# A change to a kernel

A Trainium2 kernel in raw Bass. Each change is traced through the code before it is run; then its result is given, and at the end why.

## The inputs

From the reference program:

~~~python
D_MODEL = 1024
BATCH = 1
SEQ = 512
DEPTH = 2
GRID_W = 64
CTX_LEN = 256
HEAD_DIM = 64
SCALE = HEAD_DIM ** -0.5
ROPE_HALF = HEAD_DIM // 2
ROPE_FREQS = HEAD_DIM // 4
ROPE_THETA = 10000.0
Q_BLOCK = 128
A_HEADS = 8
A_KV_HEADS = 2
B_HEADS = 8
B_KV_HEADS = 2
WINDOW = 128
C_HEADS = 8
NA_ROWS = 8
NA_COLS = 16
D_HEADS = 8
DECAY_LORA = 64
ICLR_LORA = 64
GATE_LORA = 128
GN_EPS = 64e-5
RMS_EPS = 1e-6
NEG_INF = -1e30
FFN_HIDDEN = -(-8 * D_MODEL // (3 * 256)) * 256
A_Q = A_HEADS * HEAD_DIM
A_KV = A_KV_HEADS * HEAD_DIM
B_Q = B_HEADS * HEAD_DIM
B_KV = B_KV_HEADS * HEAD_DIM
C_W = C_HEADS * HEAD_DIM
D_W = D_HEADS * HEAD_DIM
EVEN_WIDTHS = (A_Q, A_KV, A_KV, B_Q, B_KV, B_KV)
EVEN_IN = A_Q + 2 * A_KV + B_Q + 2 * B_KV
EVEN_MIX = A_Q + B_Q
D_SHIFT_W = 3 * D_W + DECAY_LORA + ICLR_LORA + GATE_LORA
ODD_IN = 3 * C_W + D_SHIFT_W
ODD_MIX = C_W + D_W
N_EVEN = (DEPTH + 1) // 2
N_ODD = DEPTH // 2
_first_inputs = first_inputs
_narrow_inputs = first_inputs
N_MOD = 6
def setup_inputs(seed=0):
    out = dict(first_inputs(seed))
    for name, value in second_inputs(seed + 1).items():
        if name != "x":
            out[name + "_2"] = value
    return out
def setup_inputs(seed=0):
    import zlib
    import numpy as np
    out = dict(_drawn_inputs(seed))
    spreads = {}
    factors = {'rpb_c': 3.354, 'ln_x_b': 2.758, 'norm_g_2': 3.632, 'ssd_conv_b_2': 7.589, 'ssd_d_2': 8.0}
    for name, (base, spread) in spreads.items():
        noise = np.random.default_rng([zlib.crc32(name.encode()), seed]).standard_normal(out[name].shape)
        drawn = base * np.exp(spread * noise) if base else spread * noise
        out[name] = jnp.asarray(drawn.astype(out[name].dtype))
    for name, factor in factors.items():
        out[name] = (out[name] * factor).astype(out[name].dtype)
    return out
~~~

## The kernel

This version passes the check below. Parts that the changes do not touch are left out, as marked.

~~~python
from contextlib import ExitStack, contextmanager
from dataclasses import dataclass
import numpy as np
import concourse.bass as bass
from concourse import mybir
F32 = mybir.dt.float32
F32R = mybir.dt.float32r
ALU = mybir.AluOpType
ACT = mybir.ActivationFunctionType
AX = mybir.AxisListType.X
P = 128
D = 1024
KD = D // P
CTX = 256
MOD_GROUPS = 4
LAT = 512
# ... lines 17 to 19 left out
HD = 64
# ... lines 21 to 32 left out
    def sb(name, shape, dt=F32):
        return ctx.enter_context(nc.sbuf_tensor(f"{name}_{nc.next_id()}", shape, dt))
# ... lines 35 to 40 left out
        self.hi, self.lo = sb(f"{name}_hi", shape, F32R), sb(f"{name}_lo", shape, F32R)
# ... lines 42 to 53 left out
        self.hi, self.lo = hi, lo
# ... lines 55 to 68 left out
class Phase:
# ... lines 70 to 92 left out
    def tiles(self):
# ... lines 94 to 98 left out
    def lo(self):
# ... lines 100 to 126 left out
        self.lo = 0 if self.both else CTX
# ... lines 128 to 144 left out
def stream(nc, xT, ones, lay, h, hidden, phases, norms, source=None, taps=None, mu=None):
    phases = planned(phases)
    kinds = {p.kind for p in phases}
    lo = lay.lo
# ... lines 149 to 160 left out
    with ExitStack() as ctx:
        sb, ps = memory(nc, ctx)
# ... lines 163 to 180 left out
        with stage(nc, *names) as (block, *sems):
# ... lines 182 to 204 left out
            def _(pe):
                def pass_over(p, s, j, spans, ks):
                    a, cols = acc[2 * s + j], slice(j * P, (j + 1) * P)
# ... lines 208 to 248 left out
            def _(act):
                def split_hi(p, i, s, tiles=(0, 1)):
                    if not (type(i) is int and p.g0 + i < 2):
                        act.wait_ge(S["tile_ready"], 2 * i + (2 * p.g0 - 2))
                    for j in tiles:
                        cols = slice(j * P, (j + 1) * P)
                        act.wait_ge(w_landed[j], i * 16 + (16 * p.g0 + 16))
                        nc.scalar.copy(ws[s].hi[:, 0:p.KT, cols], staged[:, 0:p.KT, cols]).then_inc(S["w_hi"], 1)
                def prepare(p, i, j, r):
# ... lines 258 to 265 left out
                    for b, _, t0, tn in lay.streams:
                        c = lay.column(t0)
                        into, src = h.hi[:, bass.ds(kt, 1), c:c + tn], xT[:, bass.ds(kt, 1), t0:t0 + tn]
                        if norms[r][4] and t0 == CTX:
                            into = into.rearrange("p o (c r) -> p (o r) c", c=64)
# ... lines 271 to 287 left out
                def finish(p, i, s):
# ... lines 289 to 303 left out
                    if USED[p.kind] == "in_used":
                        for j in range(p.tiles):
# ... lines 306 to 311 left out
                            for b, _, t0, tn in p.streams:
                                into = gate[j][:, t0:t0 + tn]
                                if p.kind != "store":
                                    into = z[j][:, Z0[t0]:Z0[t0] + tn]
# ... lines 316 to 350 left out
            def _(dve):
                taps_chain = Chain(dve, S["tap_done"], CONV_TAPS - 1)
                def split_lo(p, i, s, tiles=(0, 1)):
                    for j in tiles:
                        cols = slice(j * P, (j + 1) * P)
                        dve.wait_ge(S["w_hi"], 2 * i + (2 * p.g0 + j + 1))
                        nc.vector.tensor_tensor(ws[s].lo[:, 0:p.KT, cols], staged[:, 0:p.KT, cols],
                                                ws[s].hi[:, 0:p.KT, cols].bitcast(F32), ALU.subtract).then_inc(S["w_ready"], 1)
                def prepare(i, j, r):
                    kt = 2 * i + j
                    dve.wait_ge(S["h_hi"], 2 * i + (KD * r + j + 1))
                    for b, _, t0, tn in lay.streams:
                        c = lay.column(t0)
                        into, hi, src = (t[:, bass.ds(kt, 1), a:a + tn] for t, a in ((h.lo, c), (h.hi, c), (xT, t0)))
                        if norms[r][4] and t0 == CTX:
                            into, hi = (t.rearrange("p o (c r) -> p (o r) c", c=64) for t in (into, hi))
# ... lines 367 to 377 left out
                def inverse(p):
                    dve.wait_ge(S["std_ready"], p.stats + 1)
                    for _, _, t0, tn in lay.streams:
                        into, src = rstd[:, t0:t0 + tn], square[0][:, t0:t0 + tn]
                        if norms[p.stats][4] and t0 == CTX:
                            into = into.rearrange("p (c r) -> p r c", c=64)
# ... lines 384 to 387 left out
                def scaled(p, s, j, into, sem, amount):
# ... lines 389 to 392 left out
                def finish(p, i, s):
# ... lines 394 to 425 left out
                    if USED[p.kind] == "in_used":
# ... lines 427 to 433 left out
                        for j in range(2):
# ... lines 435 to 450 left out
                            if p.kind == "shift":
# ... lines 452 to 457 left out
                                nc.vector.scalar_tensor_tensor(out=summed[j][:], in0=summed[j][:], scalar=0.5, in1=z[j][:, 1:W - 1],
                                                               op0=ALU.mult, op1=ALU.subtract).then_inc(S["centred"], 1)
# ... lines 460 to 476 left out
                if source is not None:
                    for k in range(0, KD, 2):
                        dve.wait_ge(S["x_hi"], k // 2 + 1)
                        nc.vector.tensor_tensor(hidden.lo[:, k:k + 2, :], h.lo[:, k:k + 2, 0:TOK - lo].bitcast(F32),
                                                hidden.hi[:, k:k + 2, :].bitcast(F32), ALU.subtract).then_inc(S["x_ready"], 2)
# ... lines 482 to 498 left out
            def _(pool):
# ... lines 500 to 509 left out
                def store(p, i, s):
                    for j in range(p.tiles):
                        rows = p.dram[bass.ds(i * (p.tiles * P) + (p.rows + j * P if p.kind == "store" else j * P), p.kept), :]
                        if p.kind == "store":
                            pool.wait_ge(S["in_biased"], 2 * i + (p.used0 + (2 if p.single else j + 1)))
                            pool.dma_start(rows[:, p.lo:TOK], gate[j][0:p.kept, p.lo:TOK]).then_inc(stored[j], 16)
                        else:
# ... lines 517 to 521 left out
                            pool.dma_start(rows[:, CTX:TOK], final[j][:, CTX + MARGIN:CTX + MARGIN + LAT]).then_inc(stored[j], 16)
# ... lines 523 to 545 left out
def load_tokens(nc, xT, ident, parts):
    jobs = [(src, t, c0 + t) for src, c0 in parts for t in range(0, src.shape[0], P)]
    with ExitStack() as ctx:
        sb, ps = memory(nc, ctx)
        rows = [sb(f"rows{i}", [P, D]) for i in range(len(jobs))]
        turned = [ps(f"turned{i}", [P, 4, P]) for i in range(4)]
        with stage(nc, "rows_ready", "turned_ready", "turned_used") as (
# ... lines 553 to 558 left out
            def _(pe):
                pe.wait_ge(rows_ready, 16 * len(jobs))
                for i in range(len(jobs)):
                    for g in range(2):
# ... lines 563 to 565 left out
                        for k in range(4):
                            tr = nc.tensor.transpose(turned[n % 4][:, k, :], rows[i][:, (4 * g + k) * P:(4 * g + k + 1) * P],
                                                     ident[:])
                        tr.then_inc(turned_ready, 1)
# ... lines 570 to 576 left out
def opening(nc, tables, ident, packs, conds, tokens, xT, w, b_cols, modT):
# ... lines 578 to 580 left out
    with ExitStack() as ctx:
        sb, ps = memory(nc, ctx)
# ... lines 583 to 593 left out
        with stage(nc, *names) as (block, *sems):
# ... lines 595 to 607 left out
            def _(pe):
# ... lines 609 to 622 left out
                def turn_tokens(i):
                    pe.wait_ge(S[f"rows_loaded{i}"], 16)
                    for g in range(2):
# ... lines 626 to 628 left out
                        for k in range(4):
                            tr = nc.tensor.transpose(turned[n % 4][:, k, :], rows[i][:, (4 * g + k) * P:(4 * g + k + 1) * P], ident[:])
                        tr.then_inc(S["turned_ready"], 1)
# ... lines 632 to 643 left out
                for s in range(n_mod):
                    tr = nc.tensor.transpose(columns[:, s, :], mod_rows[:, s, :], ident[:])
                tr.then_inc(S["columns_ready"], 1)
# ... lines 647 to 655 left out
            def _(pool):
# ... lines 657 to 661 left out
                for dst, src in tables[1:]:
                    pool.dma_start(dst[:], src).then_inc(S["tables_loaded"], 16)
# ... lines 664 to 689 left out
        sb, ps = memory(nc, ctx)
# ... lines 691 to 713 left out
def rms_scale(nc, xT, ones, gain):
    with ExitStack() as ctx:
        sb, ps = memory(nc, ctx)
# ... lines 717 to 720 left out
        with stage(nc, "squared_even", "squared_odd", "eps_set", "summed", "std_ready", "rstd_ready") as (
                block, squared_even, squared_odd, eps_set, summed, std_ready, rstd_ready):
            @block.scalar
            def _(act):
# ... lines 725 to 728 left out
                nc.scalar.activation(std[:], total[:], ACT.Sqrt, bias=eps[:, 0:1], scale=1.0 / D).then_inc(std_ready, 1)
# ... lines 730 to 746 left out
def store_tokens(nc, xT, ident, out):
    with ExitStack() as ctx:
        sb, ps = memory(nc, ctx)
        rows = [sb(f"rows{i}", [P, D]) for i in range(LAT // P)]
        turned = [ps(f"turned{i}", [P, 4, P]) for i in range(4)]
        with stage(nc, "turned_ready", "turned_used", "stored") as (block, turned_ready, turned_used, stored):
            @block.tensor
            def _(pe):
                for n in range(2 * LAT // P):
# ... lines 756 to 758 left out
                    for k in range(4):
                        tr = nc.tensor.transpose(turned[n % 4][:, k, :], xT[:, n % 2 * 4 + k, c:c + P], ident[:])
                    tr.then_inc(turned_ready, 1)
# ... lines 762 to 768 left out
            def _(sp):
# ... lines 770 to 772 left out
                sp.wait_ge(stored, 16 * LAT // P)
def rope(nc, ident, src, dst, jobs, block_ones, swap_table, gains, cos_table, sin_table):
# ... lines 775 to 778 left out
    with ExitStack() as ctx:
        sb, ps = memory(nc, ctx)
# ... lines 781 to 786 left out
        scale = ps("scale", [P, 1024])
# ... lines 788 to 790 left out
        with stage(nc, *names) as (block, *sems):
# ... lines 792 to 842 left out
            def _(act):
                act.wait_ge(S["eps_set"], 1)
                for i, n in enumerate(normed):
# ... lines 846 to 852 left out
                    nc.scalar.activation(std[:], sums[:], ACT.Sqrt, bias=eps[:, 0:1], scale=1.0 / HD).then_inc(S["std_ready"], 1)
# ... lines 854 to 859 left out
            def _(dve):
# ... lines 861 to 886 left out
                def finish(n):
                    if jobs[n][1] >= 0:
                        dve.wait_ge(S["scale_ready"], normed.index(n) + 1)
                        dve.wait_ge(S["joined"], n + 1)
                        nc.vector.tensor_tensor(turned[n % SLOTS][:], turned[n % SLOTS][:], scale[:, 0:TOK], ALU.mult).then_inc(S["ready"], 1)
# ... lines 892 to 899 left out
            def _(pool):
                for n, (row, g) in enumerate(jobs):
# ... lines 902 to 905 left out
                    pool.dma_start(dst[row:row + P, :], turned[n % SLOTS][:]).then_inc(stored[n % SLOTS], 16)
# ... lines 907 to 918 left out
def whole_tile(i, biased=False):
    return QueryTile(CTX + P * i, ((0, 0, 512), (512, 512, 256)), tuple(range(6)), (), i if biased else -1)
def context_tile(i):
    return QueryTile(P * i, ((0, 0, CTX),), (0, 1))
def window_tile(i):
    a, b = max(0, i - 1), min(4, i + 2)
    n = P * (b - a)
    context = ((n, 0, CTX),) if n == CTX else ((n, 0, P), (n + P, P, P))
    edges = (((0, 0),) if i > 0 else ()) + (((n - P, 1),) if i < 3 else ())
    return QueryTile(CTX + P * i, ((0, CTX + P * a, n),) + context, tuple(range(2 + a, 2 + b)) + (0, 1), edges)
TILES_CTX = [context_tile(i) for i in range(CTX // P)]
TILES_WHOLE = TILES_CTX + [whole_tile(i) for i in range(LAT // P)]
TILES_WINDOW = TILES_CTX + [window_tile(i) for i in range(LAT // P)]
TILES_NEAR = [whole_tile(i, True) for i in range(LAT // P)]
def attention(nc, ident, heads, qk, q_row, k_row, per_kv, v, v_row, mix, mix_row, tiles, edge=None, sinks=None, near=None, beside=None, tables=()):
    QT = len(tiles)
    N = heads * QT
    lo = min(t.q0 for t in tiles)
    lat0 = [t.q0 for t in tiles].index(CTX)
    M0 = beside[3] if beside else 0
    MN = (6 * D - M0) // heads
    MG = MN // MOD_GROUPS
    with ExitStack() as ctx:
        sb, ps = memory(nc, ctx)
        q_raw, k_raw = ([sb(f"{n}{s}", [P, TOK]) for s in range(2)] for n in ("q_raw", "k_raw"))
# ... lines 944 to 953 stand in the diff
        raw = [ps(f"raw{s}", [P, 1024]) for s in range(2)]
        probsT_ps = ps("probsT_ps", [P, 1024])
        out_ps = ps("out_ps", [P, 512])
        aux = ps("aux", [P, 512])
        mod_ps = aux[:, 256:256 + MG]
        if beside:
            w_mod, cond, mod_rows, _ = beside
            w_mod = w_mod.rearrange("(k p) n -> p k n", p=P)
# ... lines 962 to 973 stand in the diff
            KV = heads // per_kv
            def adjusts(q):
                t = tiles[q]
                return (1 if sinks is not None else 0) + len(t.edges) + (1 if t.biased >= 0 else 0)
            per_head = sum(adjusts(q) for q in range(QT))
            def adjusted_by(n):
# ... lines 980 to 985 stand in the diff
            @block.sync
            def _(sp):
                def load_kv(g):
                    s = g % 2
                    after(sp, k_ready, g - 1)
                    after(sp, v_turned, 2 * (g - 1))
                    for half in range(2):
                        sp.dma_start(k_raw[s][HD * half:HD * half + HD, :], qk[k_row + g * HD:k_row + (g + 1) * HD, :]
                                     ).then_inc(kv_loaded[s], 16)
                    sp.dma_start(vT[s][:], v[v_row + g * HD:v_row + (g + 1) * HD, :]).then_inc(kv_loaded[s], 16)
                def load_q(h):
                    s = h % 2
                    after(sp, q_ready, h - 1)
                    for half in range(2):
                        sp.dma_start(q_raw[s][HD * half:HD * half + HD, lo:TOK], qk[q_row + h * HD:q_row + (h + 1) * HD, lo:TOK]
                                     ).then_inc(q_loaded[s], 16)
                    if near is not None:
                        after(sp, adjusted, (h - 1) * per_head)
                        for r in range(2):
                            sp.dma_start(bias[s][HD * r:HD * r + HD, :, :], near[h, :, 1 - r:15 - r, :]).then_inc(bias_loaded[s], 16)
                def load_w(h):
                    after(sp, mod_ready, h - 1)
                    sp.dma_start(wbuf[h % 2][:], w_mod[:, :, M0 + h * MN:M0 + (h + 1) * MN]).then_inc(w_loaded[h % 2], 16)
                for h in range(heads):
# ... lines 1010 to 1014 left out
                    if h + 1 < heads:
                        if (h + 1) % per_kv == 0:
                            load_kv((h + 1) // per_kv)
                        load_q(h + 1)
                    if beside:
                        load_w(h)
            @block.tensor
            def _(pe):
                def score(n):
                    h, q = divmod(n, QT)
                    s, g, t, b = h % 2, h // per_kv, tiles[q], raw[n % 2]
                    if q == 0:
                        pe.wait_ge(q_ready, h + 1)
                        pe.wait_ge(k_ready, g + 1)
                    after(pe, exp_ready, n - 1)
                    for c, key, size in t.pieces:
                        nc.tensor.matmul(b[:, c:c + size], q2[s][:, t.q0:t.q0 + P], k_hi[g % 2][:, key:key + size], start=True, stop=False)
                        mm = nc.tensor.matmul(b[:, c:c + size], q2[s][:, t.q0:t.q0 + P], k_lo[g % 2][:, key:key + size],
                                              start=False, stop=True)
                    mm.then_inc(raw_ready, 1)
# ... lines 1035 to 1044 stand in the diff
                        pe.wait_ge(kv_loaded[s], 48 * (g // 2 + 1))
                        if beside:
                            after(pe, mod_copied, g * per_kv)
                    else:
                        pe.wait_ge(v_ready, 2 * g + 1)
                    for k in ks:
                        tr = nc.tensor.transpose(aux[:, (k % 4) * HD:(k % 4 + 1) * HD], vT[s][:, k * P:(k + 1) * P], ident[0:HD, 0:HD])
                    tr.then_inc(v_turned, 1)
                def modulate(h, ks):
                    s = h % 2
                    if 0 in ks:
                        pe.wait_ge(w_loaded[s], 16 * (h // 2 + 1))
                        pe.wait_ge(v_ready, 2 * (h // per_kv) + 2)
                        after(pe, mod_copied, h)
                    for k in ks:
                        for j in range(MOD_GROUPS):
                            mm = nc.tensor.matmul(mod_ps[32 * j:32 * j + 32], cond[:, k, :], wbuf[s][:, k, j * MG:(j + 1) * MG],
# ... lines 1062 to 1085 stand in the diff
                    if lat0 and q == 1:
                        context_values(h)
                    elif q >= QT - 3 - (1 if lat0 else 0) and q < QT - (1 if lat0 else 0):
                        latent_values(h, q - (QT - 3 - (1 if lat0 else 0)))
                score(0)
                score(1)
                for n in range(N):
                    h, q = divmod(n, QT)
                    if n + 2 < N:
                        score(n + 2)
                    if h:
                        values(h - 1, q)
                    turn(n)
                    if h % per_kv == 0 and q < 2:
                        turn_v(h // per_kv, q)
                    if beside and lat0 and q == QT - 1:
                        modulate(h, range(KD))
                    if beside and not lat0 and q >= 2:
                        modulate(h, range(4) if q == 2 else range(4, KD))
                for q in range(QT):
                    values(heads - 1, q)
            @block.vector
            def _(dve):
                def split_k(g):
                    s = g % 2
                    dve.wait_ge(k_hi_ready, g + 1)
                    nc.vector.tensor_tensor(k_lo[s][:], k_raw[s][:], k_hi[s][:].bitcast(F32), ALU.subtract).then_inc(k_ready, 1)
                def split_q(h):
                    s, low = h % 2, slice(HD, P)
                    dve.wait_ge(q_hi, h + 1)
                    nc.vector.scalar_tensor_tensor(out=q2[s][low, lo:TOK], in0=q_raw[s][low, lo:TOK], scalar=HD ** -0.5,
                                                   in1=q2[s][low, lo:TOK].bitcast(F32), op0=ALU.mult, op1=ALU.subtract
                                                   ).then_inc(q_ready, 1)
                def top(n):
                    h, q = divmod(n, QT)
                    t, b = tiles[q], raw[n % 2]
                    dve.wait_ge(raw_ready, n + 1)
                    if sinks is not None:
                        nc.vector.tensor_copy(b[:, t.width:t.width + 1], sinks[:, h:h + 1]).then_inc(adjusted, 1)
                    for c, side in t.edges:
                        nc.vector.tensor_tensor(b[:, c:c + P], b[:, c:c + P], edge[:, side, :], ALU.add).then_inc(adjusted, 1)
                    if t.biased >= 0:
                        if q == 0:
                            dve.wait_ge(bias_loaded[h % 2], 32 * (h // 2 + 1))
                        r = 6 - 2 * t.biased
                        nc.vector.tensor_tensor(b[:, CTX:TOK], b[:, CTX:TOK], bias[h % 2][:, r:r + 8, :].rearrange("p a b -> p (a b)"),
                                                ALU.add).then_inc(adjusted, 1)
                    if adjusts(q):
                        dve.wait_ge(adjusted, adjusted_by(n))
                    nc.vector.tensor_reduce(ntop[n % 2][:], b[:, 0:width(q)], AX, ALU.max, negate=True).then_inc(top_ready, 1)
                def scale(n):
                    p = n % 2
                    dve.wait_ge(exp_ready, n + 1)
                    nc.vector.reciprocal(share[p][:], total[p][:]).then_inc(share_ready, 1)
# ... lines 1140 to 1145 stand in the diff
                    nc.vector.tensor_copy(mod_row[h % 2][:], mod_ps).then_inc(mod_copied, 1)
                split_k(0)
                split_q(0)
                if tables:
# ... lines 1150 to 1166 stand in the diff
            def _(act):
                def cast_k(g):
                    s = g % 2
                    act.wait_ge(kv_loaded[s], 48 * (g // 2 + 1))
                    after(act, raw_ready, (g - 1) * per_kv * QT)
                    nc.scalar.copy(k_hi[s][:], k_raw[s][:]).then_inc(k_hi_ready, 1)
                def cast_q(h):
                    s = h % 2
                    act.wait_ge(q_loaded[s], 32 * (h // 2 + 1))
                    after(act, raw_ready, (h - 1) * QT)
                    nc.scalar.mul(q2[s][:, lo:TOK], q_raw[s][:, lo:TOK], HD ** -0.5).then_inc(q_hi, 1)
                def copy_v(g, part):
                    ks = (slice(0, 4), slice(4, 6))[part]
# ... lines 1180 to 1190 stand in the diff
                                         ).then_inc(exp_ready, 1)
# ... lines 1192 to 1210 stand in the diff
                    if m == 0:
                        after(act, stored[s], 16 * (h // 2))
                    nc.scalar.copy(outT[s][:, t0:t0 + tn], out_ps[0:HD, 0:tn]).then_inc(out_copied, 1)
                def finish(h, q):
                    if lat0 and q == 1:
                        copy_out(h, 0, 0, CTX)
                    if q == QT - (2 if lat0 else 1):
                        copy_out(h, 1 if lat0 else 0, CTX, LAT)
                cast_k(0)
                cast_q(0)
                exponent(0)
                for n in range(N):
                    h, q = divmod(n, QT)
                    if q == QT - 3 and h + 1 < heads:
                        if (h + 1) % per_kv == 0:
                            cast_k((h + 1) // per_kv)
                        cast_q(h + 1)
                    if n + 1 < N:
# ... lines 1229 to 1232 left out
                    if h % per_kv == 0 and q < 2:
                        copy_v(h // per_kv, q)
                for q in range(QT):
                    finish(heads - 1, q)
            @block.gpsimd
            def _(pool):
# ... lines 1239 to 1243 left out
                def store_out(h):
                    pool.wait_ge(out_copied, (h + 1) * (2 if lat0 else 1))
                    pool.dma_start(mix[mix_row + h * HD:mix_row + (h + 1) * HD, lo:TOK], outT[h % 2][:, lo:TOK]).then_inc(stored[h % 2], 16)
# ... lines 1247 to 1258 left out
def even_mixer(nc, ident, proj, rot, mix, block_ones, swap, gains, cos, sin, edge, sinks, beside=(None, None)):
    rope(nc, ident, proj, rot, [job for m in range(5) for job in ((m * P, m), (768 + m * P, -1))], block_ones, swap, gains, cos, sin)
    attention(nc, ident, 8, rot, 0, 512, 4, proj, 640, mix, 0, TILES_WHOLE, beside=beside[0])
    attention(nc, ident, 8, rot, 768, 1280, 4, proj, 1408, mix, 512, TILES_WINDOW, edge=edge[0], sinks=sinks[0], beside=beside[1],
              tables=(edge, sinks))
RW = 512
CH = 64
NCH = TOK // CH
def rwkv_features(nc, ident, mixed, w2, a2, g2, cols, block_ones, reset_table, arrays, dec, bonus, gate, beside):
# ... lines 1268 to 1276 left out
    with ExitStack() as ctx:
        sb, ps = memory(nc, ctx)
# ... lines 1279 to 1295 left out
        with stage(nc, "lora_loaded", "lora_ready", "loaded0", "loaded1", "keys_loaded0", "keys_loaded1", "keys_loaded2", "keys_loaded3", "reset_loaded", "kk_in", "kk_squared",
# ... lines 1297 to 1308 left out
            def after(eng, sem, count):
                if count > 0:
                    eng.wait_ge(sem, count)
# ... lines 1312 to 1400 left out
            def _(act):
# ... lines 1402 to 1417 left out
                def exponents(m, d):
# ... lines 1419 to 1422 left out
                    nc.scalar.activation(alpha[d][:], alpha[d][:], ACT.Exp, scale=-RATE).then_inc(exps[d], 1)
# ... lines 1424 to 1432 left out
                for m in range(TILES):
# ... lines 1434 to 1439 left out
                    nc.scalar.copy(gat[:], Y[:, 0:TOK]).then_inc(gate_taken, 1)
# ... lines 1441 to 1443 left out
            def _(dve):
                V = nc.vector
                done = Chain(dve, feature_step, 8)
                def keys(m):
                    dve.wait_ge(keys_loaded[m], 16)
                    V.tensor_scalar(kk[m][:], k[m][:], kk_c[:, m:m + 1], None, ALU.mult).then_inc(kk_in, 1)
                def decays(m, d):
# ... lines 1451 to 1454 left out
                    if d == 0:
                        V.tensor_tensor(alpha[d][:], c[d][:], lw[d][:], ALU.subtract).then_inc(sums[d], 1)
# ... lines 1457 to 1529 left out
def rwkv_chunks(nc, ident, masks_table, arrays, mixed, dec, ys):
# ... lines 1531 to 1534 left out
    with ExitStack() as ctx:
        sb, ps = memory(nc, ctx)
# ... lines 1537 to 1554 left out
        with stage(nc, *names) as (block, *sems):
# ... lines 1556 to 1581 left out
            def _(sp):
                def heads(t, cols):
                    return t.rearrange("(h k) t -> k h t", k=P)[:, :, cols]
                def load(i, s, latent):
                    if not (type(i) is int and i < 2):
                        sp.wait_ge(S["av_t"], 2 * i - 2)
                    for d in range(2):
                        cols = bass.ds(order(i, d, latent) * CH, CH)
                        for dst, n in ((ka[s][d][:], 2), (ar[s][d][:, :, 0, :], 0), (ar[s][d][:, :, 1, :], 3), (be[s][d][:], 1)):
                            sp.dma_start(dst, heads(arrays[d, n], cols)).then_inc(loaded[s], 16)
                        sp.dma_start(vf[s][d][:], heads(mixed[2 * RW:3 * RW, :], cols)).then_inc(loaded[s], 16)
                def load_rho(i, s):
                    if not (type(i) is int and i < CC + 2):
                        sp.wait_ge(S["gf_c"], 2 * i - 2)
                    for d in range(2):
                        cols = bass.ds(order(i, d, True) * CH, CH)
                        sp.dma_start(rh[s][d][:], heads(arrays[d, 3], cols)).then_inc(rho_loaded[s], 16)
# ... lines 1599 to 1618 left out
            def _(pe):
# ... lines 1620 to 1643 left out
                def turn(out, src, name):
                    apart()
                    for h in range(H):
                        for c in corners:
                            tr = nc.tensor.matmul(out[c, h], src[c, h], ident[c, c], start=True, stop=True)
                    if name:
                        tr.then_inc(S[name], 1)
                def turn_betas(i, s, d, latent):
                    wait(pe, "lt_ready", i, d)
                    if latent:
                        pe.wait_ge(S["q_ready"], 2 * i + (d + 1 - 2 * CC))
# ... lines 1655 to 1726 left out
            def _(dve):
# ... lines 1728 to 1737 left out
                def mask_betas(i, s, d, latent):
                    wait(dve, "bar", i, d)
                    V.tensor_copy(lt[s][d][:], front[d][:, :, 0, :]).then_inc(S["lt_ready"], 1)
                    if latent:
                        V.tensor_tensor(bq[s][d][:, :, 1, :], front[d][:, :, 1, :], wide(masks[:, d, 2, :]), ALU.mult
                                        ).then_inc(S["q_ready"], 1)
# ... lines 1744 to 1802 left out
            def _(act):
                A = nc.scalar
                def take_betas(i, s, d):
                    wait(act, "bk_t", i, d)
                    A.mul(bq[s][d][:, :, 0, :], front[d][:, :, 0, :], -1.0).then_inc(S["beta_c"], 1)
                    A.copy(kt[s][d][:], front[d][:, :, 1, :]).then_inc(S["kappa_c"], 1)
                def take_values(i, s, d):
                    wait(act, "av_t", i, d)
                    A.copy(am[s][d][:, :, 0, :], front[d][:, :, 0, :]).then_inc(S["alpha_c"], 1)
# ... lines 1812 to 1858 left out
        sb, ps = memory(nc, ctx)
# ... lines 1860 to 1953 left out
GH, GK, GV = 4, 64, 128
GKW, GVW = GH * GK, GH * GV
AB_V, AB_LR, AB_Q, AB_R, AB_U, AB_G = 256, 768, 800, 1056, 1568, 2080
def gla_features(nc, proj, gate_w, gate_b, reset_table, arrays, dec):
    reset, reset_src = reset_table
    jobs = [(m, d) for m in range(2) for d in range(2)]
    N = len(jobs)
    with ExitStack() as ctx:
        sb, ps = memory(nc, ctx)
# ... lines 1963 to 1966 left out
        mag, low = several("mag", [P, TOK], N), several("low", [P, TOK], N)
# ... lines 1968 to 2057 left out
def gla_chunks(nc, ident, masks_table, arrays, proj, dec, ys):
    masks, masks_src = masks_table
    SLOTS = 4
    with ExitStack() as ctx:
        sb, ps = memory(nc, ctx)
        slots = lambda n, shape: [[sb(f"{n}{s}{d}", shape) for d in range(2)] for s in range(SLOTS)]
        keys, vf = slots("keys", [GK, 2, GH, CH]), slots("vf", [P, GH, P])
# ... lines 2065 to 2068 left out
        scaled = two("scaled", [GK, GH, GV])
        top, low = slice(0, GK), slice(GK, P)
# ... lines 2071 to 2205 left out
def gla_tail(nc, ident, ones, ys, gain, proj, spatial_w, spatial_b, v_gain, mix):
    G, NT = 4, TOK // P
    with ExitStack() as ctx:
        sb, ps = memory(nc, ctx)
# ... lines 2210 to 2224 left out
        with stage(nc, *names) as (block, *sems):
# ... lines 2226 to 2247 left out
            def _(pe):
                pe.wait_ge(S["w_in"], 32)
                for g in range(G):
                    tr = nc.tensor.transpose(wide[1][:, g * P:(g + 1) * P], w[:, g, :], ident[:])
                tr.then_inc(S["w_turned"], 1)
                pe.wait_ge(S["gelu_v"], G)
                for n in range(NT):
                    if n >= 2:
                        pe.wait_ge(S["centred_c"], n - 1)
                    for g in range(G):
                        tr = nc.tensor.transpose(by_token[n % 2][:, g * P:(g + 1) * P], v[:, g, n * P:(n + 1) * P], ident[:])
# ... lines 2259 to 2361 left out
SC = 128
# ... lines 2363 to 2365 left out
def ssd_steps(nc, ident, proj, dt_bias, a_log, reset_table, by_token, acum):
    reset, reset_src = reset_table
    R = 2 * SG * SH
    ac, eac, dtt, drt = by_token
    with ExitStack() as ctx:
        sb, ps = memory(nc, ctx)
# ... lines 2372 to 2374 left out
        with stage(nc, "loaded", "act_step", "act_turned", "dve_step", "sums_ready", "rest_ready", "all_ready", "turned_ready",
# ... lines 2376 to 2387 left out
            def _(act):
                done = Chain(act, act_step, 4)
# ... lines 2390 to 2438 left out
        sb, ps = memory(nc, ctx)
# ... lines 2440 to 2683 left out
        sb, ps = memory(nc, ctx)
# ... lines 2685 to 2806 left out
                def scale(g):
                    dve.wait_ge(S["back_p"], g + 1)
                    if g >= 2:
                        dve.wait_ge(S["ready"], g - 1)
                    for k in range(T):
                        V.scalar_tensor_tensor(
                            out=row_order(scaled_rows[g % 2][:, k, :]), in0=z[g][:, k, :].rearrange("p (c r) -> p c r", r=8),
                            scalar=gain[:, T * g + k:T * g + k + 1], in1=back_ps[g % 2][:].rearrange("p (c r) -> p c r", r=8),
                            op0=ALU.mult, op1=ALU.mult).then_inc(S["scaled_c"], 1)
# ... lines 2816 to 2860 left out
        sb, _ = memory(nc, ctx)
        xT = sb("xT", [P, KD, TOK])
        ident, ones, block_ones = sb("ident", [P, P]), sb("ones", [P, P]), sb("block_ones", [P, P])
# ... lines 2864 to 3035 left out
        before, pos = (j < t, t) if d == 0 else (j > t, 63 - t)
# ... lines 3037 to 3079 left out
~~~

## The check

Each version is built for the chip and then run in the instruction-level simulator with its race detector on. The run must end, and the outputs must be finite and agree with the reference within bounds. A version can fail by a data race, a semaphore race, a deadlock, NaN or inf, wrong values, a read of memory that it has not written, or a refusal by the build. The simulator fills memory that was never written with NaN and refuses most reads of bytes that still belong to an earlier tile. The race detector takes semaphore waits and drains, with what follows from them, as order. Queue order serves between TensorE's matmuls and transposes, except in the row-tile case below; on another engine it does not order a compute instruction's write after an earlier compute instruction's read, whatever the distance. It also counts as data races, when nothing orders them, two engines on one PSUM bank and 32-partition quadrant, reads included; two matmuls from different row tiles of one tiling mode into one bank and quadrant; and two Pool instructions in which different Q7 cores both read or both write the same 16 partitions, the cores being counted from each operand's start partition. A wait on an engine's compute instruction covers its earlier compute instructions. Most reads of SBUF or PSUM bytes last written under another tensor's name are refused, padding included.

## Change 1, to the kernel above

~~~diff
--- before.py
+++ after.py
@@ -944,10 +944,11 @@
         vT = [sb(f"vT{s}", [HD, TOK]) for s in range(2)]
         q2 = [sb(f"q2{s}", [P, TOK], F32R) for s in range(2)]
         k_hi, k_lo = ([sb(f"{n}{s}", [P, TOK], F32R) for s in range(2)] for n in ("k_hi", "k_lo"))
-        vrow = [sb(f"vrow{s}", [P, 6, HD]) for s in range(2)]
+        v_hi, v_lo = ([sb(f"{n}{s}", [P, 6, HD], F32R) for s in range(2)] for n in ("v_hi", "v_lo"))
         probs = [sb(f"probs{s}", [P, TOK]) for s in range(2)]
-        lat_T = [sb(f"lat_T{s}", [P, 6, LAT]) for s in range(2)]
-        ctx_T = [sb(f"ctx_T{s}", [P, 2, CTX]) for s in range(2)] if lat0 else None
+        lat_hi, lat_lo = ([sb(f"lat_{n}{s}", [P, 6, LAT], F32R) for s in range(2)] for n in ("hi", "lo"))
+        if lat0:
+            ctx_hi, ctx_lo = ([sb(f"ctx_{n}{s}", [P, 2, CTX], F32R) for s in range(2)] for n in ("hi", "lo"))
         outT = [sb(f"outT{s}", [HD, TOK]) for s in range(2)]
         ntop, total, share = ([sb(f"{n}{s}", [P, 1]) for s in range(2)] for n in ("ntop", "total", "share"))
         bias = [sb(f"bias{s}", [P, 14, HD]) for s in range(2)] if near is not None else None
@@ -962,12 +963,12 @@
             wbuf = [sb(f"wmod{s}", [P, KD, MN]) for s in range(2)]
             mod_row = [sb(f"mod_row{s}", [P, MG]) for s in range(2)]
         with stage(nc, "q_loaded0", "q_loaded1", "kv_loaded0", "kv_loaded1", "bias_loaded0", "bias_loaded1", "w_loaded0", "w_loaded1",
-                   "q_hi", "q_ready", "k_hi_ready", "k_ready", "v_turned", "v_ready", "raw_ready", "adjusted", "top_ready", "exp_ready",
-                   "share_ready", "scaled", "probsT_ready", "probsT_copied", "out_ready", "out_copied", "stored0", "stored1",
+                   "q_hi", "q_ready", "k_hi_ready", "k_ready", "v_turned", "v_cast", "v_ready", "raw_ready", "adjusted", "top_ready", "exp_ready",
+                   "share_ready", "scaled", "probsT_ready", "probsT_cast", "probsT_copied", "out_ready", "out_copied", "stored0", "stored1",
                    "mod_ready", "mod_copied", "mod_stored0", "mod_stored1", "passed", "tables_loaded") as (
                 block, q_loaded0, q_loaded1, kv_loaded0, kv_loaded1, bias_loaded0, bias_loaded1, w_loaded0, w_loaded1,
-                q_hi, q_ready, k_hi_ready, k_ready, v_turned, v_ready, raw_ready, adjusted, top_ready, exp_ready,
-                share_ready, scaled, probsT_ready, probsT_copied, out_ready, out_copied, stored0, stored1,
+                q_hi, q_ready, k_hi_ready, k_ready, v_turned, v_cast, v_ready, raw_ready, adjusted, top_ready, exp_ready,
+                share_ready, scaled, probsT_ready, probsT_cast, probsT_copied, out_ready, out_copied, stored0, stored1,
                 mod_ready, mod_copied, mod_stored0, mod_stored1, passed, tables_loaded):
             q_loaded, kv_loaded, bias_loaded = (q_loaded0, q_loaded1), (kv_loaded0, kv_loaded1), (bias_loaded0, bias_loaded1)
             w_loaded, stored, mod_stored = (w_loaded0, w_loaded1), (stored0, stored1), (mod_stored0, mod_stored1)
@@ -980,6 +981,24 @@
                 return n // QT * per_head + sum(adjusts(q) for q in range(n % QT + 1))
             def width(q):
                 return tiles[q].width + (1 if sinks is not None else 0)
+            def halves_of(q):
+                return [ks for ks in (tuple(range(len(tiles[q].keys)))[0:4], tuple(range(len(tiles[q].keys)))[4:6]) if ks]
+            def halves_by(n, b=2):
+                done = n // QT * sum(len(halves_of(q)) for q in range(QT)) + sum(len(halves_of(q)) for q in range(n % QT))
+                return done + min(b, len(halves_of(n % QT)))
+            def taken(n, b):
+                for p in range(n, -1, -1):
+                    if b < len(halves_of(p % QT)):
+                        return halves_by(p, b + 1)
+                return 0
+            def runs_of(q, ks):
+                t, runs = tiles[q], []
+                for c in ks:
+                    if runs and runs[-1][1] + runs[-1][2] == t.keys[c]:
+                        runs[-1][2] += 1
+                    else:
+                        runs.append([c, t.keys[c], 1])
+                return runs
             def after(eng, sem, count):
                 if count > 0:
                     eng.wait_ge(sem, count)
@@ -1035,10 +1054,11 @@
                 def turn(n):
                     t = tiles[n % QT]
                     pe.wait_ge(scaled, n + 1)
-                    after(pe, probsT_copied, n)
-                    for k in range(len(t.keys)):
-                        tr = nc.tensor.transpose(probsT_ps[:, k * P:(k + 1) * P], probs[n % 2][:, k * P:(k + 1) * P], ident[:])
-                    tr.then_inc(probsT_ready, 1)
+                    for b, ks in enumerate(halves_of(n % QT)):
+                        after(pe, probsT_copied, taken(n - 1, b))
+                        for k in ks:
+                            tr = nc.tensor.transpose(probsT_ps[:, k * P:(k + 1) * P], probs[n % 2][:, k * P:(k + 1) * P], ident[:])
+                        tr.then_inc(probsT_ready, 1)
                 def turn_v(g, part):
                     s, ks = g % 2, (range(4), range(4, 6))[part]
                     if part == 0:
@@ -1062,24 +1082,28 @@
                                                   start=(k == 0), stop=(k == KD - 1))
                     if KD - 1 in ks:
                         mm.then_inc(mod_ready, 1)
+                def split_product(out, g, k, p_hi, p_lo, start, stop):
+                    nc.tensor.matmul(out, v_hi[g % 2][:, k, :], p_hi, start=start, stop=False)
+                    nc.tensor.matmul(out, v_lo[g % 2][:, k, :], p_hi, start=False, stop=False)
+                    return nc.tensor.matmul(out, v_hi[g % 2][:, k, :], p_lo, start=False, stop=stop)
                 def context_values(h):
                     s, g = h % 2, h // per_kv
                     pe.wait_ge(v_ready, 2 * g + 2)
-                    pe.wait_ge(probsT_copied, (h + 1) * QT)
+                    pe.wait_ge(probsT_copied, halves_by((h + 1) * QT - 1))
                     after(pe, out_copied, 2 * h)
                     for k in range(2):
-                        mm = nc.tensor.matmul(out_ps[0:HD, 0:CTX], vrow[g % 2][:, k, :], ctx_T[s][:, k, :], start=(k == 0), stop=(k == 1))
+                        mm = split_product(out_ps[0:HD, 0:CTX], g, k, ctx_hi[s][:, k, :], ctx_lo[s][:, k, :], k == 0, k == 1)
                     mm.then_inc(out_ready, 1)
                 def latent_values(h, part):
                     s, g = h % 2, h // per_kv
                     if part == 0:
                         pe.wait_ge(v_ready, 2 * g + 2)
-                        pe.wait_ge(probsT_copied, (h + 1) * QT)
+                        pe.wait_ge(probsT_copied, halves_by((h + 1) * QT - 1))
                         after(pe, out_copied, 2 * h + 1 if lat0 else h)
                     for k in ((0, 2), (3, 4), (5, 1))[part]:
                         rows = [tiles[q].q0 - CTX for q in range(lat0, QT) if k in tiles[q].keys]
                         a, b = min(rows), max(rows) + P
-                        mm = nc.tensor.matmul(out_ps[0:HD, a:b], vrow[g % 2][:, k, :], lat_T[s][:, k, a:b], start=(k == 0), stop=(k == 1))
+                        mm = split_product(out_ps[0:HD, a:b], g, k, lat_hi[s][:, k, a:b], lat_lo[s][:, k, a:b], k == 0, k == 1)
                     if part == 2:
                         mm.then_inc(out_ready, 1)
                 def values(h, q):
@@ -1140,6 +1164,25 @@
                     dve.wait_ge(share_ready, n + 1)
                     w = tiles[n % QT].width
                     nc.vector.tensor_scalar(probs[p][:, 0:w], probs[p][:, 0:w], share[p][:, 0:1], None, ALU.mult).then_inc(scaled, 1)
+                def low_v(g, part):
+                    ks = (slice(0, 4), slice(4, 6))[part]
+                    dve.wait_ge(v_cast, 2 * g + part + 1)
+                    if part == 0:
+                        after(dve, out_ready, (g - 1) * per_kv * (2 if lat0 else 1))
+                    nc.vector.tensor_tensor(v_lo[g % 2][:, ks, :], aux[:, 0:(ks.stop - ks.start) * HD].rearrange("p (k v) -> p k v", v=HD),
+                                            v_hi[g % 2][:, ks, :].bitcast(F32), ALU.subtract).then_inc(v_ready, 1)
+                def low_probs(n):
+                    h, q = divmod(n, QT)
+                    t, s = tiles[q], h % 2
+                    after(dve, out_ready, (h - 1) * (2 if lat0 else 1))
+                    for b, ks in enumerate(halves_of(q)):
+                        dve.wait_ge(probsT_cast, halves_by(n, b + 1))
+                        for c, k, m in runs_of(q, ks):
+                            cols = slice(t.q0, t.q0 + P) if t.q0 < CTX else slice(t.q0 - CTX, t.q0 - CTX + P)
+                            hi, low = (ctx_hi[s], ctx_lo[s]) if t.q0 < CTX else (lat_hi[s], lat_lo[s])
+                            op = nc.vector.tensor_tensor(low[:, k:k + m, cols], probsT_ps[:, c * P:(c + m) * P].rearrange("p (k q) -> p k q", q=P),
+                                                         hi[:, k:k + m, cols].bitcast(F32), ALU.subtract)
+                        op.then_inc(probsT_copied, 1)
                 def take_mod(h):
                     dve.wait_ge(mod_ready, h + 1)
                     after(dve, mod_stored[h % 2], 16 * MOD_GROUPS * (h // 2))
@@ -1150,17 +1193,22 @@
                     dve.wait_ge(tables_loaded, 16 * len(tables))
                 top(0)
                 top(1)
+                scale(0)
                 for n in range(N):
                     h, q = divmod(n, QT)
                     if q == QT - 3 and h + 1 < heads:
                         if (h + 1) % per_kv == 0:
                             split_k((h + 1) // per_kv)
                         split_q(h + 1)
+                    if n + 2 < N:
+                        top(n + 2)
+                    if n + 1 < N:
+                        scale(n + 1)
+                    low_probs(n)
+                    if h % per_kv == 0 and q < 2:
+                        low_v(h // per_kv, q)
                     if beside and q == 0 and h:
                         take_mod(h - 1)
-                    scale(n)
-                    if n + 2 < N:
-                        top(n + 2)
                 if beside:
                     take_mod(heads - 1)
             @block.scalar
@@ -1180,11 +1228,11 @@
                     act.wait_ge(v_turned, 2 * g + part + 1)
                     if part == 0:
                         after(act, out_ready, (g - 1) * per_kv * (2 if lat0 else 1))
-                    nc.scalar.copy(vrow[g % 2][:, ks, :], aux[:, 0:(ks.stop - ks.start) * HD]).then_inc(v_ready, 1)
+                    nc.scalar.copy(v_hi[g % 2][:, ks, :], aux[:, 0:(ks.stop - ks.start) * HD].rearrange("p (k v) -> p k v", v=HD)).then_inc(v_cast, 1)
                 def exponent(n):
                     q, p = n % QT, n % 2
                     act.wait_ge(top_ready, n + 1)
-                    after(act, probsT_ready, n - 1)
+                    after(act, probsT_ready, halves_by(n - 2) if n >= 2 else 0)
                     after(act, share_ready, n - 1)
                     probs_in = raw[p][:, 0:width(q)]
                     nc.scalar.activation(probs[p][:, 0:width(q)], probs_in, ACT.Exp, bias=ntop[p][:, 0:1], accum_out=total[p][:, 0:1]
@@ -1192,19 +1240,13 @@
                 def copy_probs(n):
                     h, q = divmod(n, QT)
                     t, s = tiles[q], h % 2
-                    act.wait_ge(probsT_ready, n + 1)
                     after(act, out_ready, (h - 1) * (2 if lat0 else 1))
-                    into = ctx_T[s][:, :, t.q0:t.q0 + P] if t.q0 < CTX else None
-                    runs = []
-                    for c, k in enumerate(t.keys):
-                        if runs and runs[-1][1] + runs[-1][2] == k:
-                            runs[-1][2] += 1
-                        else:
-                            runs.append([c, k, 1])
-                    for c, k, m in runs:
-                        dst = into if into is not None else lat_T[s][:, k:k + m, t.q0 - CTX:t.q0 - CTX + P]
-                        op = nc.scalar.copy(dst, probsT_ps[:, c * P:(c + m) * P].rearrange("p (k q) -> p k q", q=P))
-                    op.then_inc(probsT_copied, 1)
+                    for b, ks in enumerate(halves_of(q)):
+                        act.wait_ge(probsT_ready, halves_by(n, b + 1))
+                        for c, k, m in runs_of(q, ks):
+                            dst = ctx_hi[s][:, k:k + m, t.q0:t.q0 + P] if t.q0 < CTX else lat_hi[s][:, k:k + m, t.q0 - CTX:t.q0 - CTX + P]
+                            op = nc.scalar.copy(dst, probsT_ps[:, c * P:(c + m) * P].rearrange("p (k q) -> p k q", q=P))
+                        op.then_inc(probsT_cast, 1)
                 def copy_out(h, m, t0, tn):
                     s = h % 2
                     act.wait_ge(out_ready, h * (2 if lat0 else 1) + m + 1)
~~~

### Trace

1. Hunks in order.
   - SBUF: `vrow` becomes `v_hi`/`v_lo`, `lat_T` becomes `lat_hi`/`lat_lo`, and `ctx_T` becomes `ctx_hi`/`ctx_lo`, all F32R.
   - Semaphores: `v_cast` and `probsT_cast` are added.
   - Helpers: `halves_of`, `halves_by`, `taken` and `runs_of` are added. `probsT_copied` and `probsT_ready` now count halves.
   - PE `turn`: transposes into `probsT_ps` are signalled per half.
   - PE values: three F32R matmuls per key go into `out_ps`.
   - DVE: `low_v` reads `aux` and increments `v_ready`. `low_probs` reads `probsT_ps` and increments `probsT_copied`.
   - DVE loop: `scale(0)` is hoisted. The order becomes split, `top(n+2)`, `scale(n+1)`, `low_probs(n)`, `low_v`, `take_mod`.
   - ACT: `copy_v` increments `v_cast`, `exponent` waits by halves, and `copy_probs` increments `probsT_cast` per half.

2. Space. `lat` grows by 2 × 6·512·4 = 24 KiB, `ctx` by 2 × 2·256·4 = 4 KiB and `v` by 2 × 6·64·4 = 3 KiB, so 31 KiB per partition. Attention's printed tensors without `beside`, sinks or bias come to about 110 KiB. With `beside` and M0 = 0, MN = 768 and `wbuf` adds 2 × 24 KiB, giving about 158 KiB. `xT` adds 24 KiB and the identity and ones tables a little. The Trainium skill's SBUF page gives about 208 KiB usable. The other residents and the actual M0 are in left-out lines, so no exact total can be formed. The printed parts do not exceed the limit.

3. Counts of halves for `TILES_WHOLE`, QT = 6. Tiles 0 and 1 have 2 keys, so one half each; tiles 2 to 5 have 6 keys, so two each. That is 10 per head.
   - `halves_by(0)` = 1, `halves_by(1)` = 2, `halves_by(2)` = 4, `halves_by(5)` = 10, `halves_by(6)` = 11.
   - `taken(2, 1)` = 4. `taken(1, 1)` falls through to 0, since no earlier tile used half 1.
   - At n = 6, `taken(5, 0)` = `halves_by(5, 1)` = 9, the first half of tile 5.
   - At n = 8 half 1, `taken(7, 1)` passes tiles 7 and 6 and lands on n = 5, giving 10.
   These cover the last user of each half.

4. Do ACT and DVE meet in a bank of `probsT_ps`? Keys 0 to 3 fill columns 0 to 511, one 2 KiB bank; keys 4 and 5 are in the next. `dve.wait_ge(probsT_cast, halves_by(n, b + 1))` holds DVE until ACT has left that half. PE returns only after `probsT_copied`, which follows DVE. No conflict in either bank.

5. Operands. The VectorE subtractions take one PSUM input and one SBUF input (`hi...bitcast(F32)`), which respects the limit of one PSUM tensor input. The matmuls read F32R on both sides and write at most 512 columns. Only the first product of key 0 has start. In the latent group key 0 appears in every tile, so its span is 0:512 and covers what follows.

6. Does hoisting `scale` break buffer reuse? `scale(n+1)` waits `exp_ready` n+2. `exponent(n+1)` waits `probsT_ready` of `halves_by(n-1)`, which follows `scaled` n. Thus `share[p]` and `probs[p]` are free of `scale(n-1)` and `turn(n-1)`. `top(n+2)` waits `raw_ready` n+3, which follows `exp_ready` n+1, so `ntop[n % 2]` has been read. Both moves are ordered.

7. `low_v` and the `aux` bank. For g = 0, part 0: PE has only `kv_loaded` to wait for, since `after(pe, mod_copied, 0)` emits nothing. It transposes and sets `v_turned` 1; ACT sets `v_cast` 1; DVE waits for 1, subtracts and sets `v_ready` 1. Part 1 waits `v_ready` 1 on PE and proceeds alike. The first group closes.

8. What of the second group, where `take_mod` matters? Take per_kv = 4, heads = 8, with `beside` given. At h = 4, q = 0, n = 24, g = 1:
   - DVE reaches `low_v(1, 0)`, whose first wait is `dve.wait_ge(v_cast, 2 * g + part + 1)`, so `v_cast` >= 3.
   - `v_cast` 3 comes from ACT `copy_v(1, 0)`, which waits `v_turned` >= 3.
   - `v_turned` 3 comes from PE `turn_v(1, 0)`, which under `if beside:` has `after(pe, mod_copied, g * per_kv)`, so `mod_copied` >= 4.
   - `mod_copied` is incremented only in `take_mod`. Before this point DVE ran `take_mod(0)`, `(1)` and `(2)`, at h = 1, 2, 3 with q = 0. The value is 3.
   - The fourth, `take_mod(3)`, is at h = 4, q = 0, textually after `low_v(1, 0)` in the same DVE iteration.

9. Can anything else raise `mod_copied` or `v_cast`? `v_cast` 1 and 2 were spent on g = 0, and the third is behind PE. PE did issue `modulate(3)` at h = 3, q = 5, so `mod_ready` is 4, but its consumer sits behind the blocked DVE wait. The ring is DVE on ACT, ACT on PE, PE on DVE. No timing opens it. In the previous text `take_mod(h - 1)` stood before `scale(n)`, and no DVE instruction waited on the V transposes, so there was no ring.

10. With another per_kv the ring stands at the first h = per_kv below heads: it needs `mod_copied` = per_kv and has per_kv − 1. Without `beside` it vanishes, since neither the PE wait nor `take_mod` exists. The callers passing `beside` are in left-out lines. `even_mixer` carries `beside[0]` and `beside[1]` through to both attentions, and `modulate`, `load_w` and `take_mod` exist only for that case.

11. Ranking. The space total stays unformed but is not shown to overflow. The banks, half counts and reorderings close. The wait ring at the second key-value group is certain on every schedule once an attention is given `beside`, which the plumbing strongly suggests. The forecast is a deadlock, with DVE at `v_cast` >= 3, ACT at `v_turned` >= 3 and PE at `mod_copied` >= 4.

Verdict before the run: it deadlocks (chance of passing: 5 in 100).

### Result

The version deadlocked.

~~~text
DeadlockException: Deadlock detected!
simulate(): machine quiescent with 23 timeline(s) still parked — deadlock:
  core 0 I-1987: parked on SemWait { wait: SyncWait { sync_type: semaphore, id: 109, ant_name: Some("q_ready_1923"), wait_mode: sem_ge_imm, wait_value: Some(6), wait_reg: None }, receive_overhead_ns: 0 }
  core 0 I-2534: parked on SemWait { wait: SyncWait { sync_type: semaphore, id: 129, ant_name: Some("mod_copied_1943"), wait_mode: sem_ge_imm, wait_value: Some(4), wait_reg: None }, receive_overhead_ns: 29 }
  core 0 I-3383: parked on SemWait { wait: SyncWait { sync_type: semaphore, id: 113, ant_name: Some("v_cast_1927"), wait_mode: sem_ge_imm, wait_value: Some(3), wait_reg: None }, receive_overhead_ns: 7 }
[cut]
~~~

## Trying a fix

Step 8 found it: `v_cast` 3 is DVE in `low_v(1, 0)`, `mod_copied` 4 is PE in `turn_v(1, 0)`. `q_ready` 6 is the sync queue's `load_q(7)`, a follower. The message is cut before ACT's wait. `take_mod(h - 1)` must precede `low_v`.

~~~diff
--- before.py
+++ after.py
@@ -1206,8 +1206,8 @@
                         scale(n + 1)
                     low_probs(n)
+                    if beside and q == 0 and h:
+                        take_mod(h - 1)
                     if h % per_kv == 0 and q < 2:
                         low_v(h // per_kv, q)
-                    if beside and q == 0 and h:
-                        take_mod(h - 1)
                 if beside:
                     take_mod(heads - 1)
~~~

`take_mod(3)` needs `mod_ready` 4, which PE's `modulate(3)` supplies before `turn_v(1, 0)`. Its increment brings `mod_copied` to 4, so PE, ACT and then `low_v(1, 0)` proceed. No count or space changes, and `aux` keeps its order: the transposes still wait for the copy out. The remaining risk is a race or wrong value in later heads that the deadlock hid, or in the left-out store lines; the printed waits show none. Chance of passing: 87 in 100.

The patched version passed the check.

The pass confirms that the patched version ends with correct values in the simulator; it was not run on a chip. The swap cures the fault. It adds no order beyond need: PE's `mod_copied` wait already puts `take_mod(h - 1)` ahead of the transposes that `low_v` awaits. Nothing of the change is given up. The `load_q(7)` reading is likely, since some of the sync loop's lines are left out.

## Why change 1 failed

The deciding rule comes from the code: each engine meets its waits in program order, and `mod_copied` is raised only by `take_mod` on the Vector engine. In the earlier kernel the copy of V out of `aux` was ACT's alone, and no Vector instruction waited directly on the V transposes.

A chip would hang too (not run): the Trainium skill's page on debugging hangs names unsatisfiable semaphore waits as a usual cause.

The trace in hindsight. The forecast of a deadlock was right. Step 8 decided it, with both thresholds exact, and step 9 closed the ring by showing no other incrementer. Recounted, 31 KiB of growth, 10 halves per head, `taken(7, 1)` = 10 and the 24 KiB `wbuf` slot all agree with the code.

The exact total that step 2 did not form and the view in steps 10 and 11 that a caller passes `beside` both rest on left-out lines. The parked `mod_copied` wait settles the latter: both places where PE waits on that semaphore serve only an attention given `beside`. The build reached simulation, so space did not refuse it, and the patched version, with the same buffers, shows that the half counts and bank handovers hold in the simulator.

To carry over. When a change gives an engine a new wait, or moves an increment that the engine raises for others, follow the wait back through the other engines. Wherever that chain needs an increment from the same engine, check for every group whose threshold is above zero that the increment stands before the wait in that engine's program order.
